# A change to a kernel

A Trainium2 kernel in raw Bass. Each change is traced through the code before it is run; then its result is given, and at the end why.

## The inputs

From the reference program:

~~~python
D_MODEL = 1024
BATCH = 1
SEQ = 256
DEPTH = 2
DEC_BATCH = 8
DEC_SEQ = 16
PAST_LEN = 512
CHUNK = 64
N_A = max(1, DEPTH // 2)
N_B = DEPTH - N_A
EPS = 1e-6
D_FF = 2816
PLE_DIM = 256
SSM_EXPAND = 2
D_INNER = SSM_EXPAND * D_MODEL
SSM_HEAD_DIM = 64
SSM_HEADS = D_INNER // SSM_HEAD_DIM
SSM_GROUPS = 4
SSM_HPG = SSM_HEADS // SSM_GROUPS
D_STATE = 128
CONV_W = 4
GN = SSM_GROUPS * D_STATE
CONV_DIM = D_INNER + 2 * GN
IN_A = D_INNER + CONV_DIM + SSM_HEADS
SSD_CHUNK = CHUNK
MLA_HEADS = 16
Q_LORA = 512
KV_LORA = 256
QK_NOPE = 64
QK_ROPE = 32
V_HEAD = 64
ROPE_BASE = 10000.0
ATTN_SCALE = (QK_NOPE + QK_ROPE) ** -0.5
Q_BLOCK = 128
kernel_name = 'yoco_ssd_mla_macaron_stream_step'
~~~

The reference program's inputs, by name, type and shape:

~~~text
x_prompt: float32 [1, 256, 1024]
x_sample: float32 [8, 16, 1024]
p_prompt: float32 [2, 1, 256, 256]
p_sample: float32 [2, 8, 16, 256]
state_conv: float32 [1, 8, 3, 3072]
state_ssm: float32 [1, 8, 32, 64, 128]
cache_kv_latent: float32 [8, 512, 256]
cache_k_rope: float32 [8, 512, 32]
ln_ffn1: float32 [2, 1024]
w1_gate: float32 [2, 1024, 2816]
w1_up: float32 [2, 1024, 2816]
w1_down: float32 [2, 2816, 1024]
ln_mix: float32 [2, 1024]
ln_ffn2: float32 [2, 1024]
w2_gate: float32 [2, 1024, 2816]
w2_up: float32 [2, 1024, 2816]
w2_down: float32 [2, 2816, 1024]
ln_ple: float32 [2, 1024]
w_ple_in: float32 [2, 256, 1024]
w_ple_gate: float32 [2, 1024, 1024]
a_in_proj: float32 [1, 1024, 5152]
a_conv_w: float32 [1, 4, 3072]
a_conv_b: float32 [1, 3072]
a_dt_bias: float32 [1, 32]
a_A_log: float32 [1, 32]
a_D: float32 [1, 32]
a_norm: float32 [1, 2048]
a_out_proj: float32 [1, 2048, 1024]
ln_kv: float32 [1024]
w_kv_a: float32 [1024, 288]
kv_norm: float32 [256]
kr_norm: float32 [32]
w_kv_b: float32 [256, 2048]
k_norm: float32 [64]
b_w_dq: float32 [1, 1024, 512]
b_q_norm: float32 [1, 512]
b_w_q_b: float32 [1, 512, 1536]
b_qn_nope: float32 [1, 64]
b_qn_rope: float32 [1, 32]
b_w_o: float32 [1, 1024, 1024]
~~~

## The kernel

This version passes the check below. Parts that the changes do not touch are left out, as marked.

~~~python
import concourse.bass as bass
from concourse import mybir
from contextlib import ExitStack
import numpy as np
F32 = mybir.dt.float32
F32R = mybir.dt.float32r
ALU = mybir.AluOpType
ACT = mybir.ActivationFunctionType
AX = mybir.AxisListType
P = 128
D_MODEL = 1024
SEQ, STREAMS, STEPS = 256, 8, 16
TOK = SEQ + STREAMS * STEPS
TT = TOK // P
KD = D_MODEL // P
# ... lines 16 to 20 left out
HPG = HEADS // GROUPS
CONV_W = 4
# ... lines 23 to 28 stand in the diff
SCALE = (NOPE + ROPE) ** -0.5
EPS = 1e-6
SLOTS = 4
AHEAD = 3
# ... lines 33 to 36 left out
BASE, WIDTH = {}, []
# ... lines 38 to 56 left out
def build(nc, T):
    ctx = ExitStack()
    with ctx:
        def sb(name, shape, dt=F32, c=ctx):
            return c.enter_context(nc.sbuf_tensor(name, shape, dt))
        def sem(name):
            return ctx.enter_context(nc.semaphore(name))
        h = sb("h", [P, KD, TOK])
        xh = sb("xh", [P, KD, TOK], F32R)
        xl = sb("xl", [P, KD, TOK], F32R)
        raw = sb("raw", [P, SLOTS, 1024])
        whi = sb("whi", [P, SLOTS, 1024], F32R)
        wlo = sb("wlo", [P, SLOTS, 1024], F32R)
        gains = sb("gains", [P, NORMS + 1, KD])
        ident = sb("ident", [P, P])
        ones = sb("ones", [P, P])
        std = sb("std", [P, TOK])
        rstd = sb("rstd", [P, 2, TOK])
# ... lines 75 to 81 stand in the diff
            tg = sb("tg", [P, 2, TOK], F32, ffn)
            tu = sb("tu", [P, 2, TOK], F32, ffn)
        XPW = 3 + SEQ + STREAMS * (3 + STEPS)
# ... lines 85 to 132 left out
        with ExitStack() as mla:
            lowA = sb("lowA", [P, 4096], F32, mla)
            lowB = sb("lowB", [P, 4096], F32, mla)
            lowC = sb("lowC", [P, 2048], F32, mla)
            Qs = sb("Qs", [P, STREAMS, MH, STEPS], F32, mla)
            with ExitStack() as split:
                wk = sb("wk", [P, 2, MH * NOPE], F32, split)
            wkl = sb("wkl", [P, 2, MH * NOPE], F32R, mla)
            wkh = sb("wkh", [P, 2, MH * NOPE], F32R, mla)
            wv = sb("wv", [P, 2, MH * VH], F32, mla)
# ... lines 143 to 149 stand in the diff
            krow = sb("krow", [P, TT, QD], F32, mla)
            rsc = sb("rsc", [P, TT, 8], F32, mla)
# ... lines 152 to 169 stand in the diff
        knf = kn[:, :, :].rearrange("p s c -> p (s c)")
        def q_rows(e):
            return knf[:, 384 * (e % 3):384 * (e % 3) + 384].rearrange("p (h d) -> p h d", h=4)
        def q_rope(e):
# ... lines 174 to 191 stand in the diff
        blk = sem("blk")
        x_ld = [sem(f"x_ld{i}") for i in range(2)]
        row_std = sem("row_std")
        const_ld = sem("const_ld")
        filled = sem("filled")
# ... lines 197 to 272 left out
        past_hi = sem("past_hi")
        past_lo = sem("past_lo")
        past_ps = sem("past_ps")
        past_sq = sem("past_sq")
        past_sum = sem("past_sum")
        past_std = sem("past_std")
# ... lines 279 to 291 stand in the diff
        cqn_ready = sem("cqn_ready")
        cq_turn_ps = sem("cq_turn_ps")
# ... lines 294 to 298 left out
        gq_ready = sem("gq_ready")
# ... lines 300 to 302 left out
        q_kept = sem("q_kept")
        w_ld = sem("w_ld")
# ... lines 305 to 308 left out
        key_rows_ready = sem("key_rows_ready")
# ... lines 310 to 314 left out
        p_masked = sem("p_masked")
        p_max_ready = sem("p_max_ready")
        p_exp_ready = sem("p_exp_ready")
        p_ready = sem("p_ready")
        pt_ps = sem("pt_ps")
        pt_ev = sem("pt_ev")
        po_ps = sem("po_ps")
# ... lines 322 to 334 stand in the diff
        mask_ld = sem("mask_ld")
        block = ctx.enter_context(nc.Block())
        MIX, PI, PG, KV, DQ, QB, WO = (BASE[x] for x in ("mix", "pi0", "pg0", "kv", "dq", "qb", "wo"))
        PIN_BANK, PG_BANK = (4, 5, 6, 0, 1, 2, 3, 4), (5, 6, 0, 1)
        KV_BANK = (2, 3, 5)
        ITEMS = 6
        EX_BANK = (0, 1, 4, 5)
        UNITS = 2 * STREAMS
# ... lines 343 to 363 left out
        def tiles(t, w=P):
            return slice(t * w, (t + 1) * w)
# ... lines 366 to 371 stand in the diff
            return (tg, tu, rstd)[k // 2][:, k % 2, :] if k < 6 else sqt[:, :] if k == 6 else sqacc[:, 1, :]
        def samp(t):
            return t[:, SAMP0:XPW].rearrange("p (s t) -> p s t", s=STREAMS)
        @block.sync
        def _(sp):
            sp.dma_start(h[:, 0:4, :], T["x"][:, 0:4, :]).then_inc(x_ld[0], 16)
# ... lines 378 to 387 left out
        def _(pool):
            c = [KD]
            def step(ins):
                c[0] += 1
                ins.then_inc(sq_step, 1)
                pool.wait_ge(sq_step, c[0])
# ... lines 394 to 451 left out
            pool.dma_start(T["kvl"], ckv[:, :, :]).then_inc(out_st, 16)
            pool.dma_start(T["kr"], krow[:, :, NOPE:QD]).then_inc(out_st, 16)
# ... lines 454 to 460 stand in the diff
            pool.wait_ge(gq_ready, 2)
            for e in range(4 * TT):
                t, H2, x, qr = e % TT, ROPE // 2, q_rope(e), q_rows(e)[:, :, NOPE:QD]
# ... lines 464 to 468 left out
                step(pool.tensor_tensor(qr, x, bc(cosr[:, t, :], (P, 4, ROPE), 1), ALU.mult))
                pool.tensor_tensor(qr[:, :, 0:H2], qr[:, :, 0:H2], xs_[:, :, H2:ROPE], ALU.subtract)
                pool.tensor_tensor(qr[:, :, H2:ROPE], qr[:, :, H2:ROPE], xs_[:, :, 0:H2], ALU.add).then_inc(q_rows_ready, 1)
# ... lines 472 to 525 stand in the diff
            squares(7)
            for k in range(KD):
                pool.wait_ge(h_new, 8 * NORMS + k + 1)
                pool.dma_start(T["y"][:, k, :], h[:, k, :]).then_inc(out_st, 16)
            pool.wait_ge(out_st, 16 * (3 + KD))
        @block.scalar
        def _(act):
            A = nc.scalar.activation
            c = [0]
            def step(ins):
                c[0] += 1
                ins.then_inc(act_chain, 1)
                act.wait_ge(act_chain, c[0])
            def hi_split(n, i=0):
                if n >= NBLK:
                    return
                r = n % SLOTS
                act.wait_ge(raw_loaded[r], i * 16 + 16 * (n // SLOTS + 1))
                act.wait_ge(blk, i * SLOTS + (n + 1))
                w = WIDTH[n]
                A(whi[:, r, 0:w], raw[:, r, 0:w], ACT.Copy).then_inc(hi_ready, 1)
# ... lines 547 to 771 left out
            def q_square(e):
                cg, t = divmod(e, TT)
# ... lines 774 to 777 left out
            def q_evac(e):
                cg, t = divmod(e, TT)
                act.wait_ge(q_turn_ps, e + 1)
                src = bank[6 + e % 2][0:QD, :].rearrange("p (h t) -> p h t", h=4)
                if t < 2:
                    A(Qp[0:QD, 4 * cg:4 * cg + 4, tiles(t)], src, ACT.Copy, scale=gq[0:QD, 2:3]).then_inc(q_kept, 1)
                else:
                    A(Qs[0:QD, :, 4 * cg:4 * cg + 4, :],
                      bank[6 + e % 2][0:QD, :].rearrange("p (h b q) -> p b h q", h=4, q=STEPS),
                      ACT.Copy, scale=gq[0:QD, 2:3]).then_inc(q_kept, 1)
# ... lines 788 to 794 stand in the diff
                        q_square(0)
                    if t < 2:
# ... lines 797 to 829 left out
            act.wait_ge(w_ld, 16 * 5)
            for k in range(2):
                A(wkh[:, k, :], wk[:, k, :], ACT.Copy).then_inc(wk_hi, 1)
            for v in range(4):
                act.wait_ge(vp_ps, v + 1)
# ... lines 835 to 841 stand in the diff
                    act.wait_ge(key_turn_ps, 4)
                else:
                    act.wait_ge(past_sum, w - 1)
                A(kn[:, w % 2, 0:512], bank[w % 2][:, :], ACT.Square).then_inc(past_sq, 1)
            def p_exp(x):
# ... lines 847 to 849 left out
                A(Pb[:, s, 128:384], Pb[:, s, 128:384], ACT.Exp, bias=sm[:, o + 3:o + 4], scale=SCALE,
                  accum_out=sm[:, o + 5:o + 6]).then_inc(p_exp_ready, 1)
# ... lines 852 to 854 left out
            for x in range(MH):
                if x + 1 < MH:
# ... lines 857 to 864 stand in the diff
                past_square(4 * x + 3)
# ... lines 866 to 902 stand in the diff
            for b in range(8):
                hi_split(WO + b + 3)
            act.wait_ge(blk, CRED + WO + 8)
# ... lines 906 to 911 left out
        def _(dve):
            V = nc.vector
            c = [0]
            def step(ins):
                c[0] += 1
                ins.then_inc(dve_chain, 1)
                dve.wait_ge(dve_chain, c[0])
            def lo_split(n, i=0):
                if n >= NBLK:
                    return
                r, w = n % SLOTS, WIDTH[n]
                dve.wait_ge(hi_ready, i * SLOTS + (n + 1))
                V.tensor_tensor(wlo[:, r, 0:w], raw[:, r, 0:w], whi[:, r, 0:w].bitcast(F32),
                                ALU.subtract).then_inc(lo_ready, 1)
# ... lines 926 to 1298 left out
            dve.wait_ge(w_ld, 16 * 5)
            for t in range(TT):
                dve.wait_ge(cq_std, t + 1)
                step(V.reciprocal(rsc[:, t, 4:5], rsc[:, t, 2:3]))
# ... lines 1303 to 1310 stand in the diff
                V.tensor_tensor(xl[:, k, :], bank[4 + k][:, 0:TOK], xh[:, k, :].bitcast(F32), ALU.subtract).then_inc(cq_lo, 1)
            def q_sums(e):
                o = 24 * (e % 2)
                dve.wait_ge(q_sq, e + 1)
                v = sq5[:, e % 2, 0:384].rearrange("p (h d) -> p h d", h=4)
                V.reduce_sum(sm[:, o:o + 4], v[:, :, 0:NOPE], axis=AX.X)
# ... lines 1317 to 1323 stand in the diff
                    if e == 0:
                        q_sums(0)
# ... lines 1326 to 1345 left out
            for w in range(ITEMS):
# ... lines 1347 to 1361 left out
                V.tensor_tensor(kv_[:, :, 0:NOPE], src, bc(sm[:, o + 16:o + 24], (P, 8, NOPE), 2), ALU.mult).then_inc(key_rows_ready, 1)
            dve.wait_ge(ex_ps, ITEMS)
            for k in range(2):
                dve.wait_ge(wk_hi, k + 1)
# ... lines 1366 to 1376 stand in the diff
                dve.wait_ge(qk_ps, x + 1)
                if x >= 2:
                    dve.wait_ge(pt_ps, x - 1)
                V.tensor_tensor(Pb[:, s, 0:384], bank[4 + s][:, 0:384], mk, ALU.add).then_inc(p_masked, 1)
                dve.wait_ge(p_masked, x + 1)
# ... lines 1382 to 1388 left out
            for x in range(MH):
# ... lines 1390 to 1394 left out
                V.tensor_scalar(Pb[:, s, 0:128], Pb[:, s, 0:128], sm[:, o + 6:o + 7], None, ALU.mult)
                V.tensor_scalar(Pb[:, s, 128:384], Pb[:, s, 128:384], sm[:, o + 7:o + 8], None, ALU.mult).then_inc(p_ready, 1)
                for i in range(4):
# ... lines 1398 to 1447 stand in the diff
                                ALU.subtract).then_inc(ol_ready, 1)
            for b in range(8):
                lo_split(WO + b + 3)
                dve.wait_ge(blk, CRED + WO + b + 1)
                V.tensor_tensor(h[:, b, :], h[:, b, :], bank[2 + b % 4][:, 0:TOK], ALU.add).then_inc(h_new, 1)
# ... lines 1453 to 1458 left out
        def _(pe):
            M = nc.tensor.matmul
# ... lines 1461 to 1823 left out
            pe.wait_ge(key_rows_ready, ITEMS)
            def p_scores(x):
                if x >= 2:
                    pe.wait_ge(p_masked, x - 1)
# ... lines 1828 to 1833 stand in the diff
                    pe.wait_ge(past_lo, b + 1)
                if w >= 2:
# ... lines 1836 to 1845 left out
            for x in range(MH):
# ... lines 1847 to 1850 left out
                pe.wait_ge(p_ready, x + 1)
                for j in range(3):
                    ins = nc.tensor.transpose(bank[6][:, tiles(j)], Pb[:, x % 2, tiles(j)], ident[:, :])
                ins.then_inc(pt_ps, 1)
                past_expand(4 * x + 2)
# ... lines 1856 to 1861 stand in the diff
                M(o[:, 128:256], v0, PT[:, 128:256], start=True, stop=False)
                M(o[:, 128:256], v1, PT[:, 256:384], start=False, stop=True).then_inc(po_ps, 1)
                past_expand(4 * x + 3)
            pe.wait_ge(wkT_ld, 64)
            pe.wait_ge(ol_ready, MH // 2)
            pe.wait_ge(past_sq, 8 * STREAMS)
            for j in range(8):
                if j >= 4:
                    pe.wait_ge(qc_ev, j - 3)
                for k in range(2):
                    for hh in range(2):
# ... lines 1873 to 1943 stand in the diff
            for b in range(8):
                weights(WO + b)
                if b >= 4:
                    pe.wait_ge(h_new, 48 + b - 3)
                product(bank[2 + b % 4][:, 0:TOK], (WO + b) % SLOTS, 0, KD, *X, True, True).then_inc(blk, 1)
# ... lines 1949 to 1954 left out
def kernel(**inp):
    import concourse.bacc as bacc
    from concourse.bass_utils import run_bass_kernel_spmd
    A = {k: np.asarray(v) for k, v in inp.items()}
# ... lines 1959 to 1961 left out
        b0 = BASE[stage] + first
# ... lines 1963 to 1967 left out
        down, at = tile_blocks(A[f"w{s}_down"][l]), [0, 8, 15, 22]
# ... lines 1969 to 1991 left out
    for cg in range(4):
# ... lines 1993 to 2002 left out
    arr = {"stream": stream, "x": feat(both(A["x_prompt"], A["x_sample"]))}
# ... lines 2004 to 2024 left out
    arr["cos"] = np.tile(np.cos(ang_).astype(f32), 2).reshape(TT, P, -1).transpose(1, 0, 2)
    arr["sin"] = np.tile(np.sin(ang_).astype(f32), 2).reshape(TT, P, -1).transpose(1, 0, 2)
# ... lines 2027 to 2035 left out
    diag = np.where((cl // 64) <= (row // 64), 0.0, -1e30).astype(f32)
    arr["mk"] = np.concatenate([diag, np.zeros((P, P), f32), diag], 1)
# ... lines 2038 to 2044 stand in the diff
    T = {}
    sent = {}
    for name, a in arr.items():
        sent[f"in_{name}"] = np.ascontiguousarray(a)
        T[name] = nc.dram_tensor(f"in_{name}", a.shape, F32, kind="ExternalInput").ap()
    for name, shape in outs.items():
        T[name] = nc.dram_tensor(f"out_{name}", shape, F32, kind="ExternalOutput").ap()
# ... lines 2052 to 2065 left out
    return tuple(np.ascontiguousarray(o) for o in outs_)
~~~

## The check

Each version is built for the chip and then run in the instruction-level simulator with its race detector on. The run must end, and the outputs must be finite and agree with the reference within bounds. A version can fail by a data race, a semaphore race, a deadlock, NaN or inf, wrong values, a read of memory that it has not written, or a refusal by the build. The simulator fills memory that was never written with NaN and refuses most reads of bytes that still belong to an earlier tile.

## Change 1, to the kernel above

~~~diff
--- before.py
+++ after.py
@@ -23,6 +23,7 @@
 CONV_DIM = D_INNER + 2 * GROUPS * N
 KC = CONV_DIM // P
 PAST = 512
+KEYS = PAST + STEPS
 MH, NOPE, ROPE, VH = 16, 64, 32, 64
 QD = NOPE + ROPE
 Q_LORA, KV_LORA = 512, 256
@@ -75,7 +76,8 @@
         sqt = sb("sqt", [P, TOK])
         sqacc = sb("sqacc", [P, 2, TOK])
         rows = sb("rows", [P, 2, TT])
-        bank = [ctx.enter_context(nc.psum_tensor(f"bank{i}", [P, 512], F32)) for i in range(8)]
+        pair = [ctx.enter_context(nc.psum_tensor(f"pair{i}", [P, 2, 512], F32)) for i in range(4)]
+        bank = [pair[i // 2][:, i % 2, :] for i in range(8)]
         with ExitStack() as ffn:
             ah = sb("ah", [P, KF, TOK], F32R, ffn)
             al = sb("al", [P, KF, TOK], F32R, ffn)
@@ -143,7 +145,7 @@
             with ExitStack() as emb:
                 phi = sb("phi", [P, 2, TOK], F32R, emb)
                 plo = sb("plo", [P, 2, TOK], F32R, emb)
-            cTh = sb("cTh", [P, 2, 2, PAST], F32R, mla)
+            cTh = sb("cTh", [P, 2, 2, KEYS], F32R, mla)
             ckv = sb("ckv", [P, TT, KV_LORA], F32, mla)
             cT = sb("cT", [P, 2, TOK], F32, mla)
             krT = sb("krT", [P, TOK], F32, mla)
@@ -152,18 +154,21 @@
             cosr = sb("cosr", [P, TT, ROPE], F32, mla)
             sinr = sb("sinr", [P, TT, ROPE], F32, mla)
             with ExitStack() as split:
-                cTb = sb("cTb", [P, 2, 2, PAST], F32, split)
-            cTl = sb("cTl", [P, 2, 2, PAST], F32R, mla)
+                cTb = sb("cTb", [P, 2, 2, KEYS], F32, split)
+            cTl = sb("cTl", [P, 2, 2, KEYS], F32R, mla)
             sq5 = sb("sq5", [P, 2, 512], F32, mla)
             rsn = sb("rsn", [P, MH], F32, mla)
             kn = sb("kn", [P, 2, 8 * QD], F32, mla)
             Pb = sb("Pb", [P, 2, 640], F32, mla)
             gq = sb("gq", [P, 3], F32, mla)
-            gr = sb("gr", [P, ROPE], F32, mla)
-            sm = sb("sm", [P, 128], F32, mla)
+            sm = sb("sm", [P, 96], F32, mla)
         Kp = lowA[:, :].rearrange("p (h t) -> p h t", h=MH)
         wkT = lowA[:, :].rearrange("p (h c) -> p h c", h=MH)
-        QC = lowB[:, :].rearrange("p (k b h q) -> p k b h q", k=2, b=STREAMS, h=MH)
+        OL = lowB[:, :].rearrange("p (k b h q) -> p k b h q", k=2, b=STREAMS, h=MH)
+        QCh = whi[:, :, :].rearrange("p s c -> p (s c)").rearrange("p (k b h q) -> p k b h q", k=2, b=STREAMS, h=MH)
+        QCl = wlo[:, :, :].rearrange("p s c -> p (s c)").rearrange("p (k b h q) -> p k b h q", k=2, b=STREAMS, h=MH)
+        PTs = lowA[:, 0:2560].rearrange("p (s k q) -> p s k q", s=2, k=5)
+        craw = lowA[:, 2560:3584].rearrange("p (k t) -> p k t", k=2)
         Qp = lowB[:, :].rearrange("p (h t) -> p h t", h=MH)
         cnat = lowC[:, :].rearrange("p (s k c) -> p s k c", s=2, k=4)
         Vp = lowC[:, :].rearrange("p (k c) -> p k c", k=2)
@@ -174,18 +179,22 @@
             return knf[:, 1152 + 128 * (e % 2):1280 + 128 * (e % 2)].rearrange("p (h d) -> p h d", h=4)
         q_sin = knf[:, 1408:1536].rearrange("p (h d) -> p h d", h=4)
         PT = rstd[:, :, :].rearrange("p a t -> p (a t)")[:, 0:640]
-        ol = std[:, 0:KV_LORA]
-        rbn = sqt[:, 0:2 * P].rearrange("p (g t) -> p g t", g=2)
+        gr = sq5[:, 1, 480:512]
+        rsT = std
+        rsT2 = sqt
         ksq = sqacc[:, :, :].rearrange("p a t -> p (a t)")[:, 0:STREAMS * 4 * MH].rearrange(
-            "p (b s h) -> p b s h", b=STREAMS, s=4)
-        krTb = ckv[:, 0:2, :].rearrange("p a c -> p (a c)")
+            "p (s b h) -> p s b h", b=STREAMS, s=4)
+        vnew = ckv[:, 0:2, :]
         cqr = lowC[:, 0:TT * Q_LORA].rearrange("p (t c) -> p t c", t=TT)
         qgr = Pb[:, 0, 0:Q_LORA]
-        mk = krTb[:, 0:TOK]
+        mk = ckv[:, 0:2, :].rearrange("p a c -> p (a c)")[:, 0:TOK]
         praw = cTb[:, 0, :, 0:TOK]
         kvg = kn[:, 0, 0:KV_LORA + ROPE]
-        rq = sq5
-        rk = kn
+        kraw = sq5[:, :, :].rearrange("p a c -> p (a c)")[0:3 * ROPE, 0:KEYS]
+        def q_stack(b):
+            return (xh if b < STREAMS // 2 else xl)[:, 2 * (b % 4):2 * (b % 4) + 2, SEQ:TOK]
+        def k_stack(b):
+            return wkh[0:3 * ROPE, b % 2, 0:KEYS]
         raw_loaded = [sem(f"raw_loaded{i}") for i in range(4)]
         hi_ready = sem("hi_ready")
         lo_ready = sem("lo_ready")
@@ -279,13 +288,14 @@
         past_rstd = sem("past_rstd")
         wkT_ld = sem("wkT_ld")
         qc_ps = sem("qc_ps")
+        qc_hi = sem("qc_hi")
         qc_ev = sem("qc_ev")
-        new_rq = sem("new_rq")
-        new_rt = sem("new_rt")
-        new_rk = sem("new_rk")
-        rq_ready = sem("rq_ready")
-        rt_done = sem("rt_done")
-        rk_ready = sem("rk_ready")
+        stack_hi = sem("stack_hi")
+        stack_lo = sem("stack_lo")
+        rs_turn_ps = sem("rs_turn_ps")
+        rs_ev = sem("rs_ev")
+        rs_st = sem("rs_st")
+        rk_ld = [sem(f"rk_ld{i}") for i in range(2)]
         s_added = sem("s_added")
         cq_ready = sem("cq_ready")
         cq_std = sem("cq_std")
@@ -322,13 +332,11 @@
         oh_ready = sem("oh_ready")
         ol_ready = sem("ol_ready")
         c_ld = [sem(f"c_ld{i}") for i in range(2)]
-        kr_ld = sem("kr_ld")
+        rope_ld = sem("rope_ld")
         cn_ld = [sem(f"cn_ld{i}") for i in range(2)]
         sc_ps = sem("sc_ps")
         s_max_ready = sem("s_max_ready")
         s_exp_ready = sem("s_exp_ready")
-        s_out_ready = sem("s_out_ready")
-        s_turn_ps = sem("s_turn_ps")
         s_out_kept = sem("s_out_kept")
         s_head_ps = sem("s_head_ps")
         out_st = sem("out_st")
@@ -366,6 +374,14 @@
         def bc(ap, shape, axis):
             return ap.unsqueeze(axis).broadcast_to(shape)
         acs_rows = nc.dram_tensor("acs_rows", (HEADS, TOK), F32, kind="Internal").ap()
+        rs_rows = nc.dram_tensor("rs_rows", (STREAMS, MH, KEYS), F32, kind="Internal").ap()
+        kr_rows = nc.dram_tensor("kr_rows", (ROPE, STREAMS * STEPS), F32, kind="Internal").ap()
+        def rs_past(b0, b1, at, n):
+            return bass.AP(rs_rows.tensor, b0 * MH * KEYS + at, [[KEYS, MH * (b1 - b0)], [1, n]])
+        def rs_spread(u):
+            return bass.AP(rs_rows.tensor, u * (MH // 2) * KEYS, [[KEYS, MH // 2], [0, STEPS], [1, KEYS]])
+        def kr_spread(b):
+            return bass.AP(kr_rows.tensor, b * STEPS, [[0, 3], [STREAMS * STEPS, ROPE], [1, STEPS]])
         def acs_spread(g, t):
             return bass.AP(acs_rows.tensor, HPG * g * TOK + t * P, [[0, P], [TOK, HPG], [1, P]])
         def sq_in(k):
@@ -454,7 +470,7 @@
             squares(5)
             pool.wait_ge(blk, CRED + DQ)
             pool.dma_start(qgr, T["qgr"]).then_inc(w_ld, 16)
-            pool.dma_start(gr[:], T["gr"]).then_inc(w_ld, 16)
+            pool.dma_start(gr, T["gr"]).then_inc(w_ld, 16)
             pool.dma_start(gq[:, 0:2], T["gq"]).then_inc(w_ld, 16)
             pool.dma_start(wk[:], T["wk"]).then_inc(w_ld, 16)
             pool.dma_start(wv[:], T["wv"]).then_inc(w_ld, 16)
@@ -472,54 +488,75 @@
             pool.wait_ge(out_st, 16 * 3)
             pool.wait_ge(cT_ready, 1)
             pool.dma_start(mk, T["mk"]).then_inc(mask_ld, 16)
+            pool.dma_start(kr_rows, krT[NOPE:QD, SEQ:TOK]).then_inc(rope_ld, 16)
+            pool.memset(Pb[:, :, KEYS:640], 0.0).then_inc(filled, 1)
+            pool.wait_ge(rs_ev, 1)
+            pool.dma_start(bass.AP(rs_rows.tensor, PAST, [[KEYS, MH], [MH * KEYS, STREAMS], [1, STEPS]]),
+                           rsT2[0:MH, P:2 * P]).then_inc(rs_st, 16)
+            pool.wait_ge(stack_hi, 2)
+            for x in (xh, xl):
+                for r in range(2):
+                    pool.dma_start(x[ROPE * r:ROPE * r + ROPE, :, SEQ:TOK], x[NOPE:QD, :, SEQ:TOK]).then_inc(rope_ld, 16)
             for b in range(STREAMS):
                 if b >= 2:
                     pool.wait_ge(past_ps, 8 * (b - 1))
-                pool.dma_start(cTb[:, b % 2, :, :], T["cacheT"][b]).then_inc(c_ld[b % 2], 16)
+                pool.dma_start(cTb[:, b % 2, :, 0:PAST], T["cacheT"][b]).then_inc(c_ld[b % 2], 16)
+            pool.wait_ge(rs_ev, 2)
+            pool.dma_start(rs_past(0, 6, 0, 3 * P), rsT[0:6 * MH, :]).then_inc(rs_st, 16)
+            pool.dma_start(rs_past(0, 6, 3 * P, P), rsT2[0:6 * MH, 0:P]).then_inc(rs_st, 16)
             for x in range(0, MH, MH // 4):
                 pool.wait_ge(qk_ps, x + MH // 4)
                 pool.dma_start(wkT[0:QD, x:x + MH // 4], T["wkT"][:, x:x + MH // 4]).then_inc(wkT_ld, 16)
-            def past_latent(b):
+            def past_keys(b):
                 if b < 2:
                     pool.wait_ge(past_ps, 8 * (STREAMS - 1 + b))
+                    pool.dma_start(cTb[:, b, :, 0:PAST], T["cacheT"][b]).then_inc(c_ld[b], 16)
                 else:
-                    pool.wait_ge(sc_ps, 2 * (b - 1))
-                pool.dma_start(cTb[:, b % 2, :, :], T["cacheT"][b]).then_inc(c_ld[b % 2], 16)
-                if b < 2:
-                    pool.wait_ge(po_ps, MH)
+                    pool.wait_ge(qc_ps, 8)
+                    pool.wait_ge(past_lo, STREAMS + b)
+                    pool.dma_start(craw, T["cacheT"][b]).then_inc(c_ld[b % 2], 16)
+            def past_rope(b):
+                if b:
+                    pool.wait_ge(stack_lo, 2 + b)
                 else:
-                    pool.wait_ge(po_ps, MH + 2 * (b - 1))
+                    pool.wait_ge(rope_ld, 80)
+                pool.dma_start(kraw[:, 0:PAST], T["krcT"][b]).then_inc(rope_ld, 16)
+                pool.dma_start(kraw[:, PAST:KEYS], kr_spread(b)).then_inc(rope_ld, 16)
+            def past_values(b):
+                pool.wait_ge(po_ps, MH + 2 * max(b - 1, 0))
                 pool.dma_start(cnat[:, b % 2], T["cache"][b]).then_inc(cn_ld[b % 2], 16)
-            def past_rope(b):
-                if b == 0:
-                    pool.wait_ge(p_masked, MH)
-                    pool.memset(krTb[:, :], 0.0).then_inc(filled, 1)
-                    pool.wait_ge(filled, 5)
-                else:
-                    pool.wait_ge(sc_ps, 2 * b)
-                pool.dma_start(krTb[NOPE:QD], T["krcT"][b]).then_inc(kr_ld, 16)
-            past_latent(0)
+                pool.dma_start(vnew[0:STEPS, b % 2, :], ckv[STEPS * b:STEPS * b + STEPS, 2, :]).then_inc(cn_ld[b % 2], 16)
+            def past_rstd_rows(u):
+                if u >= 2:
+                    pool.wait_ge(s_added, u - 1)
+                pool.dma_start(kn[:, u % 2, 0:KEYS], rs_spread(u)).then_inc(rk_ld[u % 2], 16)
+            past_keys(0)
             past_rope(0)
-            pool.wait_ge(key_rows_ready, ITEMS)
-            for g in range(2):
-                pool.tensor_copy(rq[:, 0, tiles(g)].rearrange("p (h q) -> p h q", h=8),
-                                 bc(rsn[:, 8 * g:8 * g + 8], (P, 8, STEPS), 2)).then_inc(new_rq, 1)
-            pool.wait_ge(past_rstd, 1)
-            for u in range(UNITS):
-                b, g = divmod(u, 2)
-                if u == 0:
-                    pool.wait_ge(new_rt, 1)
-                if u >= 2:
-                    pool.wait_ge(rt_done, u - 1)
-                for st in range(4):
-                    ins = pool.tensor_copy(rq[:, u % 2, tiles(st)].rearrange("p (h q) -> p h q", h=8),
-                                           bc(ksq[:, b, st, 8 * g:8 * g + 8], (P, 8, STEPS), 2))
-                ins.then_inc(rq_ready, 1)
-                if b + 1 < STREAMS:
-                    if g == 0:
-                        past_latent(b + 1)
-                    else:
-                        past_rope(b + 1)
+            past_keys(1)
+            pool.wait_ge(rs_st, 16 * 3)
+            pool.wait_ge(past_sum, 8 * STREAMS)
+            past_rstd_rows(0)
+            past_rstd_rows(1)
+            pool.wait_ge(p_masked, MH)
+            pool.memset(vnew, 0.0).then_inc(filled, 1)
+            pool.wait_ge(filled, 6)
+            past_values(0)
+            past_values(1)
+            pool.wait_ge(rs_ev, 3)
+            pool.dma_start(rs_past(6, 8, 0, 3 * P), rsT[0:2 * MH, :]).then_inc(rs_st, 16)
+            pool.dma_start(rs_past(6, 8, 3 * P, P), rsT2[0:2 * MH, 0:P]).then_inc(rs_st, 16)
+            past_rope(1)
+            for u in range(2, UNITS):
+                b = u // 2
+                if u % 2 == 0:
+                    past_keys(b)
+                    past_rope(b)
+                if u == 12:
+                    pool.wait_ge(rs_st, 16 * 5)
+                past_rstd_rows(u)
+                if u % 2:
+                    past_values(b)
+            pool.wait_ge(cn_ld[1], 32 * 4)
             pool.wait_ge(cn_ld[1], 16 * 4)
             squares(6)
             pool.dma_start(praw, T["p"][1]).then_inc(p_ld, 16)
@@ -788,7 +825,8 @@
             act.wait_ge(gq_ready, 1)
             for cg in range(4):
                 for b in range(2):
-                    hi_split(QB + 2 * cg + b + 3)
+                    if QB + 2 * cg + b + 3 < WO:
+                        hi_split(QB + 2 * cg + b + 3)
                 for t in range(TT):
                     e = 3 * cg + t
                     if e == 0:
@@ -835,7 +873,7 @@
                 A(Vp[:, v // 2, 512 * (v % 2):512 * (v % 2) + 512], bank[4 + v][:, :], ACT.Copy).then_inc(vp_ev, 1)
             def past_split(b):
                 act.wait_ge(c_ld[b % 2], 16 * (b // 2 + 1))
-                A(cTh[:, b % 2], cTb[:, b % 2], ACT.Copy).then_inc(past_hi, 1)
+                A(cTh[:, b % 2, :, 0:PAST], cTb[:, b % 2, :, 0:PAST], ACT.Copy).then_inc(past_hi, 1)
             def past_square(w):
                 act.wait_ge(past_ps, w + 1)
                 if w < 2:
@@ -857,8 +895,23 @@
                     p_exp(x + 1)
                 past_square(4 * x)
                 past_square(4 * x + 1)
+                if x == 1:
+                    act.wait_ge(rs_turn_ps, 1)
+                    A(rsT2[0:MH, P:2 * P], bank[2][0:MH, 0:P], ACT.Copy).then_inc(rs_ev, 1)
                 act.wait_ge(pt_ps, x + 1)
                 A(PT[:, 0:384], bank[6][:, 0:384], ACT.Copy).then_inc(pt_ev, 1)
+                if x in (2, 4):
+                    y = (xh, xl)[x // 4]
+                    act.wait_ge(q_kept, 12)
+                    A(y[NOPE:QD, :, SEQ:TOK], Qs[NOPE:QD, 2 * x - 4:2 * x, :, :].rearrange("p b h q -> p (b h q)").rearrange(
+                        "p (k c) -> p k c", k=KD), ACT.Copy).then_inc(stack_hi, 1)
+                if x == MH - 2:
+                    act.wait_ge(past_sum, 48)
+                    A(ksq[:, :, 0:6], ksq[:, :, 0:6], ACT.Sqrt, bias=EPS, scale=1.0 / NOPE).then_inc(past_std, 1)
+                if x == MH - 1:
+                    act.wait_ge(rs_turn_ps, 2)
+                    A(rsT[0:6 * MH, :], bank[2][0:6 * MH, 0:3 * P], ACT.Copy)
+                    A(rsT2[0:6 * MH, 0:P], bank[2][0:6 * MH, 3 * P:4 * P], ACT.Copy).then_inc(rs_ev, 1)
                 if x % 2 and 2 <= x // 2 + 1 < STREAMS:
                     past_split(x // 2 + 1)
                 past_square(4 * x + 2)
@@ -866,37 +919,61 @@
                 if x % 2:
                     act.wait_ge(po_ps, x + 1)
                     A(xh[:, x // 2, 0:SEQ], bank[7 if x // 2 % 2 else 3][:, 0:SEQ], ACT.Copy).then_inc(oh_ready, 1)
+            def keys_split(b):
+                s = b % 2
+                act.wait_ge(c_ld[s], 16 * (STREAMS // 2 + b // 2 + 1))
+                if b >= 2:
+                    act.wait_ge(sc_ps, 2 * b - 2)
+                A(cTh[:, s, :, 0:PAST], craw if b >= 2 else cTb[:, s, :, 0:PAST], ACT.Copy)
+                A(cTh[:, s, :, PAST:KEYS], cT[:, :, SEQ + STEPS * b:SEQ + STEPS * b + STEPS], ACT.Copy).then_inc(past_hi, 1)
+                act.wait_ge(rope_ld, 80 + 32 * (b + 1))
+                A(k_stack(b), kraw, ACT.Copy).then_inc(stack_hi, 1)
             act.wait_ge(past_sum, 8 * STREAMS)
-            A(ksq[:], ksq[:], ACT.Sqrt, bias=EPS, scale=1.0 / NOPE).then_inc(past_std, 1)
+            A(ksq[:, :, 6:8], ksq[:, :, 6:8], ACT.Sqrt, bias=EPS, scale=1.0 / NOPE).then_inc(past_std, 1)
+            keys_split(0)
             for j in range(8):
                 act.wait_ge(qc_ps, j + 1)
                 for k in range(2):
-                    ins = A(QC[:, k, :, 2 * j:2 * j + 2, :],
+                    ins = A(QCh[:, k, :, 2 * j:2 * j + 2, :],
                             bank[j % 4][:, tiles(k, 2 * P)].rearrange("p (h b q) -> p b h q", h=2, b=STREAMS), ACT.Copy)
-                ins.then_inc(qc_ev, 1)
-            act.wait_ge(new_rt, 1)
-            A(rbn[:, :, :], bank[4][:, 0:2 * P].rearrange("p (g t) -> p g t", g=2), ACT.Copy).then_inc(new_rk, 1)
-            def s_rstd(u):
-                act.wait_ge(rt_done, u + 1)
+                ins.then_inc(qc_hi, 1)
+            act.preload_act_table(ACT.Exp)
+            act.wait_ge(rs_turn_ps, 3)
+            act.wait_ge(rs_st, 16 * 3)
+            A(rsT[0:2 * MH, :], bank[4][0:2 * MH, 0:3 * P], ACT.Copy)
+            A(rsT2[0:2 * MH, 0:P], bank[4][0:2 * MH, 3 * P:4 * P], ACT.Copy).then_inc(rs_ev, 1)
+            def s_exp(u):
+                s, o = u % 2, 64 + 8 * (u % 2)
+                act.wait_ge(s_max_ready, u + 1)
+                A(Pb[:, s, 0:KEYS], Pb[:, s, 0:KEYS], ACT.Exp, bias=sm[:, o + 2:o + 3], scale=SCALE,
+                  accum_out=sm[:, o + 4:o + 5]).then_inc(s_exp_ready, 1)
+            def s_turned(u):
+                b, g = divmod(u, 2)
+                act.wait_ge(pt_ps, MH + u + 1)
+                if g == 0 and b >= 2:
+                    act.wait_ge(po_ps, MH + 2 * b - 2)
+                A(PTs[:, b % 2, 0:4, tiles(g)], bank[6].rearrange("p (k q) -> p k q", k=4), ACT.Copy)
+                A(PTs[:, b % 2, 4, tiles(g)], bank[0][:, 0:P], ACT.Copy).then_inc(pt_ev, 1)
+            def s_latent(n):
+                b, k = divmod(n, 2)
+                act.wait_ge(po_ps, MH + n + 1)
+                A(OL[:, k, b, :, :], bank[1 if k else 7][:, 0:256].rearrange("p (h q) -> p h q", h=MH),
+                  ACT.Copy).then_inc(s_out_kept, 1)
+            s_exp(0)
+            keys_split(1)
+            for u in range(UNITS):
                 if u >= 2:
-                    act.wait_ge(s_added, u - 1)
-                A(rk[:, u % 2, 0:512], bank[3][:, :], ACT.Copy).then_inc(rk_ready, 1)
-            def s_exp(u):
-                b = u // 2
-                act.wait_ge(s_max_ready, u + 1)
-                s, o = u % 2, 64 + 8 * (u % 2)
-                A(Pb[:, s, 0:PAST], Pb[:, s, 0:PAST], ACT.Exp, bias=sm[:, o + 2:o + 3], scale=SCALE, accum_out=sm[:, o + 4:o + 5])
-                new = Pb[:, s, PAST + 16 * b:PAST + 16 * b + 16]
-                A(new, new, ACT.Exp, bias=sm[:, o + 2:o + 3], scale=SCALE, accum_out=sm[:, o + 5:o + 6]).then_inc(s_exp_ready, 1)
-            s_rstd(0)
-            s_exp(0)
-            for u in range(UNITS):
-                act.wait_ge(pt_ps, MH + u + 1)
-                A(PT[:, 0:512], bank[6][:, :], ACT.Copy)
-                A(PT[:, 512:640], bank[0][:, 0:P], ACT.Copy).then_inc(pt_ev, 1)
+                    s_latent(u - 2)
                 if u + 1 < UNITS:
-                    s_rstd(u + 1)
                     s_exp(u + 1)
+                s_turned(u)
+                if u % 2 == 0 and 2 <= u // 2 + 2 < STREAMS:
+                    keys_split(u // 2 + 2)
+            act.wait_ge(sc_ps, UNITS)
+            for b in range(AHEAD):
+                hi_split(WO + b)
+            for n in range(UNITS - 2, UNITS):
+                s_latent(n)
             for x in range(MH // 2):
                 act.wait_ge(s_head_ps, x + 1)
                 A(xh[:, x, SEQ:TOK], bank[x % 2][:, 0:P], ACT.Copy).then_inc(oh_ready, 1)
@@ -1303,8 +1380,8 @@
                 V.scalar_tensor_tensor(out=cqr[:, t, :], in0=cqr[:, t, :], scalar=rsc[:, t, 4:5], in1=qgr,
                                        op0=ALU.mult, op1=ALU.mult).then_inc(cqn_ready, 1)
             V.tensor_tensor(gq[:, 2:3], gq[:, 0:1], gq[:, 1:2], ALU.mult).then_inc(gq_ready, 1)
-            V.tensor_tensor(cosr[:], cosr[:], bc(gr[:], (P, TT, ROPE), 1), ALU.mult)
-            V.tensor_tensor(sinr[:], sinr[:], bc(gr[:], (P, TT, ROPE), 1), ALU.mult).then_inc(gq_ready, 1)
+            V.tensor_tensor(cosr[:], cosr[:], bc(gr, (P, TT, ROPE), 1), ALU.mult)
+            V.tensor_tensor(sinr[:], sinr[:], bc(gr, (P, TT, ROPE), 1), ALU.mult).then_inc(gq_ready, 1)
             dve.wait_ge(gq_ready, 2)
             for k in range(4):
                 dve.wait_ge(cq_hi, k + 1)
@@ -1317,7 +1394,8 @@
                 V.reduce_sum(sm[:, o + 4:o + 8], v[:, :, NOPE:QD], axis=AX.X).then_inc(q_sum, 1)
             for cg in range(4):
                 for b in range(2):
-                    lo_split(QB + 2 * cg + b + 3)
+                    if QB + 2 * cg + b + 3 < WO:
+                        lo_split(QB + 2 * cg + b + 3)
                 for t in range(TT):
                     e, s = 3 * cg + t, (3 * cg + t) % 2
                     o = 24 * s
@@ -1366,11 +1444,12 @@
                 V.tensor_tensor(wkl[:, k, :], wk[:, k, :], wkh[:, k, :].bitcast(F32), ALU.subtract).then_inc(wk_lo, 1)
             def past_split(b):
                 dve.wait_ge(past_hi, b + 1)
-                V.tensor_tensor(cTl[:, b % 2], cTb[:, b % 2], cTh[:, b % 2].bitcast(F32), ALU.subtract).then_inc(past_lo, 1)
+                V.tensor_tensor(cTl[:, b % 2, :, 0:PAST], cTb[:, b % 2, :, 0:PAST], cTh[:, b % 2, :, 0:PAST].bitcast(F32),
+                                ALU.subtract).then_inc(past_lo, 1)
             def past_sums(w):
                 b, st, g = w // 8, w // 2 % 4, w % 2
                 dve.wait_ge(past_sq, w + 1)
-                V.reduce_sum(ksq[:, b, st, 8 * g:8 * g + 8], kn[:, w % 2, 0:512].rearrange("p (h d) -> p h d", h=8),
+                V.reduce_sum(ksq[:, st, b, 8 * g:8 * g + 8], kn[:, w % 2, 0:512].rearrange("p (h d) -> p h d", h=8),
                              axis=AX.X).then_inc(past_sum, 1)
             def p_max(x):
                 s, o = x % 2, 48 + 8 * (x % 2)
@@ -1398,50 +1477,65 @@
                     past_sums(4 * x + i)
                     if i == 1 and x % 2 and 2 <= x // 2 + 1 < STREAMS:
                         past_split(x // 2 + 1)
+                    if x == MH - 2 and i < 3:
+                        dve.wait_ge(past_std, 1)
+                        V.reciprocal(ksq[:, :, 2 * i:2 * i + 2], ksq[:, :, 2 * i:2 * i + 2]).then_inc(past_rstd, 1)
+                    if x == 6 and i in (1, 3):
+                        y = (xh, xl)[i // 2]
+                        dve.wait_ge(rope_ld, 80)
+                        V.tensor_tensor(y[NOPE:QD, :, SEQ:TOK],
+                                        Qs[NOPE:QD, 4 * (i // 2):4 * (i // 2) + 4, :, :].rearrange("p b h q -> p (b h q)").rearrange(
+                                            "p (k c) -> p k c", k=KD), y[NOPE:QD, :, SEQ:TOK].bitcast(F32),
+                                        ALU.subtract).then_inc(stack_lo, 1)
                 if x % 2:
                     dve.wait_ge(oh_ready, x // 2 + 1)
                     V.tensor_tensor(xl[:, x // 2, 0:SEQ], bank[7 if x // 2 % 2 else 3][:, 0:SEQ],
                                     xh[:, x // 2, 0:SEQ].bitcast(F32), ALU.subtract).then_inc(ol_ready, 1)
-            dve.wait_ge(past_std, 1)
-            V.reciprocal(ksq[:], ksq[:]).then_inc(past_rstd, 1)
+            def keys_split(b):
+                s = b % 2
+                new = slice(SEQ + STEPS * b, SEQ + STEPS * b + STEPS)
+                dve.wait_ge(past_hi, STREAMS + b + 1)
+                V.tensor_tensor(cTl[:, s, :, 0:PAST], craw if b >= 2 else cTb[:, s, :, 0:PAST], cTh[:, s, :, 0:PAST].bitcast(F32),
+                                ALU.subtract)
+                V.tensor_tensor(cTl[:, s, :, PAST:KEYS], cT[:, :, new], cTh[:, s, :, PAST:KEYS].bitcast(F32),
+                                ALU.subtract).then_inc(past_lo, 1)
+                lo = slice(ROPE, 2 * ROPE)
+                dve.wait_ge(stack_hi, 2 + b + 1)
+                V.tensor_tensor(k_stack(b)[lo, :], kraw[lo, :], k_stack(b)[lo, :].bitcast(F32), ALU.subtract).then_inc(stack_lo, 1)
+            dve.wait_ge(past_std, 2)
+            V.reciprocal(ksq[:, :, 6:8], ksq[:, :, 6:8]).then_inc(past_rstd, 1)
+            keys_split(0)
+            for j in range(8):
+                dve.wait_ge(qc_hi, j + 1)
+                for k in range(2):
+                    ins = V.tensor_tensor(QCl[:, k, :, 2 * j:2 * j + 2, :],
+                                          bank[j % 4][:, tiles(k, 2 * P)].rearrange("p (h b q) -> p b h q", h=2, b=STREAMS),
+                                          QCh[:, k, :, 2 * j:2 * j + 2, :].bitcast(F32), ALU.subtract)
+                ins.then_inc(qc_ev, 1)
             def s_max(u):
-                b, g = divmod(u, 2)
                 s, o = u % 2, 64 + 8 * (u % 2)
+                p, r = (t[:, s, 0:KEYS].rearrange("p (a t) -> p a t", a=2) for t in (Pb, kn))
                 dve.wait_ge(pt_ps, MH + max(u - 1, 0))
-                step(V.memset(Pb[:, s, PAST:640], 0.0))
-                new = slice(PAST + 16 * b, PAST + 16 * b + 16)
-                nk = slice(16 * b, 16 * b + 16)
-                if u == 0:
-                    dve.wait_ge(new_rk, 1)
-                dve.wait_ge(rk_ready, u + 1)
+                dve.wait_ge(rk_ld[s], 16 * (u // 2 + 1))
                 dve.wait_ge(sc_ps, u + 1)
-                V.tensor_tensor(Pb[:, s, 0:PAST], bank[2][:, :], rk[:, s, 0:512], ALU.mult)
-                step(V.tensor_tensor(Pb[:, s, new], bank[5][:, nk], rbn[:, g, nk], ALU.mult))
-                V.tensor_tensor(Pb[:, s, 0:PAST], Pb[:, s, 0:PAST], bank[4][:, :], ALU.add)
-                V.tensor_tensor(Pb[:, s, new], Pb[:, s, new], bank[5][:, P + 16 * b:P + 16 * b + 16], ALU.add).then_inc(s_added, 1)
+                step(V.tensor_tensor(p, pair[1][:, :, 0:KEYS // 2], r, ALU.mult))
+                V.tensor_tensor(p, p, pair[2][:, :, 0:KEYS // 2], ALU.add).then_inc(s_added, 1)
                 dve.wait_ge(s_added, u + 1)
-                V.reduce_max(sm[:, o:o + 1], Pb[:, s, 0:PAST], axis=AX.X)
-                step(V.reduce_max(sm[:, o + 1:o + 2], Pb[:, s, new], axis=AX.X))
-                step(V.tensor_tensor(sm[:, o + 3:o + 4], sm[:, o:o + 1], sm[:, o + 1:o + 2], ALU.max))
-                V.tensor_scalar(sm[:, o + 2:o + 3], sm[:, o + 3:o + 4], -SCALE, None, ALU.mult).then_inc(s_max_ready, 1)
-            def s_latent(u):
-                b, g = divmod(u, 2)
-                dve.wait_ge(s_turn_ps, u + 1)
-                V.tensor_copy(QC[:, :, b, 8 * g:8 * g + 8, :],
-                              bank[1][:, 0:256].rearrange("p (k h q) -> p k h q", k=2, h=8)).then_inc(s_out_kept, 1)
+                step(V.reduce_max(sm[:, o:o + 1], Pb[:, s, 0:KEYS], axis=AX.X))
+                V.tensor_scalar(sm[:, o + 2:o + 3], sm[:, o:o + 1], -SCALE, None, ALU.mult).then_inc(s_max_ready, 1)
             s_max(0)
+            keys_split(1)
             for u in range(UNITS):
-                o = 64 + 8 * (u % 2)
+                s, o = u % 2, 64 + 8 * (u % 2)
                 dve.wait_ge(s_exp_ready, u + 1)
-                step(V.tensor_tensor(sm[:, o + 6:o + 7], sm[:, o + 4:o + 5], sm[:, o + 5:o + 6], ALU.add))
-                step(V.reciprocal(sm[:, o + 7:o + 8], sm[:, o + 6:o + 7]))
-                if u:
-                    s_latent(u - 1)
+                step(V.reciprocal(sm[:, o + 5:o + 6], sm[:, o + 4:o + 5]))
+                V.tensor_scalar(Pb[:, s, 0:KEYS], Pb[:, s, 0:KEYS], sm[:, o + 5:o + 6], None, ALU.mult).then_inc(p_ready, 1)
                 if u + 1 < UNITS:
                     s_max(u + 1)
-                dve.wait_ge(po_ps, MH + u + 1)
-                V.tensor_scalar(ol[:, :], bank[7][:, 256:512], sm[:, o + 7:o + 8], None, ALU.mult).then_inc(s_out_ready, 1)
-            s_latent(UNITS - 1)
+                if u % 2 == 0 and 2 <= u // 2 + 2 < STREAMS:
+                    keys_split(u // 2 + 2)
+            for b in range(AHEAD):
+                lo_split(WO + b)
             for x in range(MH // 2):
                 dve.wait_ge(oh_ready, MH // 2 + x + 1)
                 V.tensor_tensor(xl[:, x, SEQ:TOK], bank[x % 2][:, 0:P], xh[:, x, SEQ:TOK].bitcast(F32),
@@ -1828,6 +1922,11 @@
                 out = bank[4 + x % 2]
                 M(out[:, 0:128], Qp[0:QD, x, 0:128], Kp[0:QD, x, 0:128], start=True, stop=True)
                 M(out[:, 128:384], Qp[0:QD, x, 128:256], Kp[0:QD, x, 0:256], start=True, stop=True).then_inc(qk_ps, 1)
+            def rs_turn(out, b0, b1):
+                for st in range(4):
+                    ins = nc.tensor.transpose(out[0:MH * (b1 - b0), tiles(st)], ksq[:, st, b0:b1, :].rearrange("p b h -> p (b h)"),
+                                              ident[:, :])
+                ins.then_inc(rs_turn_ps, 1)
             def past_expand(w):
                 b, st, g = w // 8, w // 2 % 4, w % 2
                 if w % 8 == 0:
@@ -1856,6 +1955,11 @@
                 pe.wait_ge(pt_ev, x + 1)
                 if x % 2 == 0 and x >= 4:
                     pe.wait_ge(ol_ready, x // 2 - 1)
+                if x == 0:
+                    nc.tensor.transpose(bank[2][0:MH, 0:P], rsn[:, :], ident[:, :]).then_inc(rs_turn_ps, 1)
+                elif x == MH - 1:
+                    pe.wait_ge(past_rstd, 3)
+                    rs_turn(bank[2], 0, 6)
                 o = bank[7 if x // 2 % 2 else 3][VH * (x % 2):VH * (x % 2) + VH, :]
                 v0, v1 = (Vp[:, k, VH * x:VH * x + VH] for k in range(2))
                 M(o[:, 0:128], v0, PT[:, 0:128], start=True, stop=True)
@@ -1873,71 +1977,60 @@
                         x = 2 * j + hh
                         ins = M(bank[j % 4][:, tiles(2 * k + hh)], wkT[0:QD, x, tiles(k)], Qs[0:QD, :, x, :], start=True, stop=True)
                 ins.then_inc(qc_ps, 1)
-            pe.wait_ge(new_rq, 2)
-            for g in range(2):
-                ins = nc.tensor.transpose(bank[4][:, tiles(g)], rq[:, 0, tiles(g)], ident[:, :])
-            ins.then_inc(new_rt, 1)
+            pe.wait_ge(past_rstd, 4)
+            rs_turn(bank[4], 6, 8)
+            pe.wait_ge(stack_lo, 2)
             pe.wait_ge(qc_ev, 8)
-            pe.wait_ge(new_rk, 1)
-            def s_nope(u):
+            pe.wait_ge(rs_ev, 3)
+            def s_scores(u):
                 b, g = divmod(u, 2)
+                s = b % 2
                 if g == 0:
-                    pe.wait_ge(c_ld[b % 2], 16 * (STREAMS // 2 + b // 2 + 1))
+                    pe.wait_ge(past_lo, STREAMS + b + 1)
+                    pe.wait_ge(stack_lo, 2 + b + 1)
                 if u:
                     pe.wait_ge(s_added, u)
-                for k in range(2):
-                    q = QC[:, k, b, 8 * g:8 * g + 8, :].rearrange("p h q -> p (h q)")
-                    M(bank[2][:, :], q, cTb[:, b % 2, k, :], start=k == 0, stop=k == 1)
-                    M(bank[5][:, 0:P], q, cT[:, k, SEQ:TOK], start=k == 0, stop=k == 1)
-            def s_rope(u):
-                b, g = divmod(u, 2)
-                if u:
-                    pe.wait_ge(rk_ready, u)
-                pe.wait_ge(rq_ready, u + 1)
-                for st in range(4):
-                    ins = nc.tensor.transpose(bank[3][:, tiles(st)], rq[:, u % 2, tiles(st)], ident[:, :])
-                ins.then_inc(rt_done, 1)
-                if g == 0:
-                    pe.wait_ge(kr_ld, 16 * (b + 1))
-                q = Qs[0:QD, b, 8 * g:8 * g + 8, :].rearrange("p h q -> p (h q)")
-                M(bank[4][:, :], q, krTb[0:QD, :], start=True, stop=True)
-                M(bank[5][:, P:2 * P], q, krT[0:QD, SEQ:TOK], start=True, stop=True).then_inc(sc_ps, 1)
-            def s_turn(u):
-                pe.wait_ge(s_out_ready, u + 1)
-                if u:
-                    pe.wait_ge(s_out_kept, u)
-                for k in range(2):
-                    ins = nc.tensor.transpose(bank[1][:, tiles(k)], ol[:, tiles(k)], ident[:, :])
-                ins.then_inc(s_turn_ps, 1)
-            s_nope(0)
-            s_rope(0)
+                for a in range(2):
+                    t, out = slice(264 * a, 264 * a + 264), pair[1][:, a, 0:264]
+                    for k in range(2):
+                        qh, ql = (q[:, k, b, 8 * g:8 * g + 8, :].rearrange("p h q -> p (h q)") for q in (QCh, QCl))
+                        M(out, qh, cTh[:, s, k, t], start=k == 0, stop=False)
+                        M(out, qh, cTl[:, s, k, t], start=False, stop=False)
+                        M(out, ql, cTh[:, s, k, t], start=False, stop=k == 1)
+                for a in range(2):
+                    ins = M(pair[2][:, a, 0:264], q_stack(b)[0:3 * ROPE, g, :], k_stack(b)[:, 264 * a:264 * a + 264],
+                            start=True, stop=True)
+                ins.then_inc(sc_ps, 1)
+            def s_values(n):
+                b, c = divmod(n, 2)
+                pe.wait_ge(pt_ev, MH + 2 * b + 2)
+                pe.wait_ge(cn_ld[b % 2], 32 * (b // 2 + 1))
+                if b:
+                    pe.wait_ge(s_out_kept, n - 1)
+                for j in range(5):
+                    v = cnat[:, b % 2, j, tiles(c)] if j < 4 else vnew[:, b % 2, tiles(c)]
+                    ins = M(bank[1 if c else 7][:, 0:256], v, PTs[:, b % 2, j, :], start=j == 0, stop=j == 4)
+                ins.then_inc(po_ps, 1)
+            s_scores(0)
             for u in range(UNITS):
-                b = u // 2
                 if u + 1 < UNITS:
-                    s_nope(u + 1)
-                if u:
-                    s_turn(u - 1)
-                pe.wait_ge(s_exp_ready, u + 1)
+                    s_scores(u + 1)
+                if u >= 2:
+                    s_values(u - 2)
+                pe.wait_ge(p_ready, MH + u + 1)
+                pe.wait_ge(pt_ev, MH + u)
                 for j in range(5):
                     ins = nc.tensor.transpose(bank[6][:, tiles(j)] if j < 4 else bank[0][:, 0:P], Pb[:, u % 2, tiles(j)], ident[:, :])
                 ins.then_inc(pt_ps, 1)
-                if u + 1 < UNITS:
-                    s_rope(u + 1)
-                pe.wait_ge(pt_ev, MH + u + 1)
-                if u % 2 == 0:
-                    pe.wait_ge(cn_ld[b % 2], 16 * (b // 2 + 1))
-                for j in range(5):
-                    ins = M(bank[7][:, 256:512], PT[:, tiles(j)], cnat[:, b % 2, j, :] if j < 4 else ckv[:, 2, :],
-                            start=j == 0, stop=j == 4)
-                ins.then_inc(po_ps, 1)
-            s_turn(UNITS - 1)
+            s_values(UNITS - 2)
+            s_values(UNITS - 1)
             pe.wait_ge(s_out_kept, 2 * STREAMS)
             for x in range(MH):
                 if x % 2 == 0 and x >= 4:
                     pe.wait_ge(ol_ready, MH // 2 + x // 2 - 1)
                 o = bank[x // 2 % 2][VH * (x % 2):VH * (x % 2) + VH, 0:P]
                 for k in range(2):
-                    ins = M(o, wv[:, k, VH * x:VH * x + VH], QC[:, k, :, x, :], start=k == 0, stop=k == 1)
+                    ins = M(o, wv[:, k, VH * x:VH * x + VH], OL[:, k, :, x, :], start=k == 0, stop=k == 1)
                 if x % 2:
                     ins.then_inc(s_head_ps, 1)
             pe.wait_ge(ol_ready, MH)
@@ -2038,7 +2131,7 @@
     cache = A["cache_kv_latent"]
     arr["cache"] = cache.reshape(STREAMS, 4, P, KV_LORA).transpose(0, 2, 1, 3)
     arr["cacheT"] = cache.reshape(STREAMS, PAST, 2, P).transpose(0, 3, 2, 1)
-    arr["krcT"] = A["cache_k_rope"].transpose(0, 2, 1)
+    arr["krcT"] = np.tile(A["cache_k_rope"].transpose(0, 2, 1), (1, 3, 1))
     outs = {"y": (P, KD, TOK), "ssm_p": (GROUPS, P, 512), "ssm_s": (GROUPS, P, STREAMS, 512),
             "conv": (P, KC, 27), "kvl": (P, TT, KV_LORA), "kr": (P, TT, ROPE)}
     nc = bacc.Bacc("TRN2", target_bir_lowering=False, num_devices=1)
~~~

### Trace

1. Hunks in order.
- `KEYS` = 528. `pair` holds four two-bank PSUM tensors, and `bank[i]` becomes a view of them.
- `cTh`, `cTb`, `cTl` widen to 528. `gr` moves into `sq5[:, 1, 480:512]`, and `sm` shrinks to 96.
- New views: `OL` on lowB, `QCh`/`QCl` on whi/wlo, `PTs`/`craw` on lowA, `rsT`/`rsT2` on std/sqt, `vnew`/`mk` on ckv, `kraw` on sq5, stacks on xh/xl and wkh.
- Semaphores: `qc_hi`, `stack_hi`, `stack_lo`, `rs_turn_ps`, `rs_ev`, `rs_st`, `rk_ld`, `rope_ld` are new; the `new_*`, `rq_*`, `s_turn_ps` family goes.
- DRAM scratch `rs_rows`, `kr_rows` with spreading access patterns.
- Pool: a rewritten load schedule, `past_keys`, `past_rope`, `past_values`, `past_rstd_rows`.
- ACT: query stacks, two-part Sqrt, `keys_split`, `s_turned`, `s_latent`, late WO splits.
- DVE: partial reciprocals, low parts, `QCl`, a paired-bank `s_max`, probabilities normalised before the transpose.
- PE: `rs_turn`, split-precision `s_scores`, `s_values`. Host: `krcT` tiled three times.

2. Space and extents. `cTh` and its kin grow by 2·2·16·4 = 256 bytes each, which is small. `craw` spans 1024 columns, `PTs` 2·5·256 = 2560, so together they end at 3584 of 4096. The highest `sm` column is 72+23 = 95, below 96. `kraw` is 528 of 1024 columns on 96 partitions. Each fits.

3. Query stack. Are the three row groups consistent? ACT writes the rounded part to rows 64:96 of xh at x=2 (streams 0:4) and of xl at x=4 (streams 4:8). Pool waits `stack_hi` 2 and copies rows 64:96 to 0:32 and 32:64. DVE waits `rope_ld` 80 (one `kr_rows` DMA plus four copies, 5·16) and overwrites 64:96 with the remainder. Query rows are hi, hi, lo; key rows are hi, lo, hi. The sum is hi·hi + hi·lo + lo·hi. Column block 2·(b%4)+g holds heads 8g to 8g+7 of stream b. Correct.

4. Key slot reuse. For b=2, ACT waits `sc_ps` 2, the end of stream 0's two units, before rewriting slot 0. For b=7 it waits 12, the end of stream 5. For b=0, `past_sum` 64 follows every `past_expand`, so `wkh` and `cTh` are free. Closed.

5. Rstd rows. `rs_st` reaches 16 from the new keys and 48 after two DMAs for streams 0:6. ACT waits 48 before rewriting `rsT`, `rsT2`. Units 0 to 11 read rows of streams 0 to 5; at u=12 Pool waits 80. Slot reuse in `kn` waits `s_added` u-1. That holds at u=2 (1) and at u=15 (14).

6. Pb padding. DVE's memset of the tail is gone; Pool now zeroes `Pb[:, :, KEYS:640]` once and increments `filled` to 5. Does anything order that with PE's first transpose of columns 512:640? Pool waits `filled` 6 before it issues `past_rope(1)`. ACT's `keys_split(1)` waits `rope_ld` 144, DVE's `keys_split(1)` waits `stack_hi` 4, and DVE's first tail `p_ready` comes after it. PE waits `p_ready` 17. The chain is complete.

7. Tail banks. Scores use banks 2 to 5, transposes 6 and 0, values 7 and 1. `s_scores(u)` waits `s_added` u before rewriting pairs 1 and 2. `s_values(n)` waits `s_out_kept` n-1 before rewriting the bank of n-2. The bank 6 transpose of unit u waits `pt_ev` MH+u. No overlap appears here.

8. Pool's load order, by hand. Before the loop: `past_keys(0)`, `past_rope(0)`, `past_keys(1)`, rstd rows 0 and 1, `past_values(0)`, `past_values(1)`, rstd stores, `past_rope(1)`. The loop is `for u in range(2, UNITS): b = u // 2`. At u=2, b=1, and `if u % 2 == 0` runs `past_keys(1)` and `past_rope(1)` again. At u=3, `past_values(1)` runs again. At u=4, b=2; at u=14, b=7. So stream 1 is loaded twice. Do other counts expect two loads? The end wait `cn_ld[1], 32 * 4` covers streams 1, 3, 5, 7 once each, while the program issues 5·32 = 160. They do not.

9. Is the second `past_keys(1)` held back? Its branch for b<2 waits `past_ps` 8·8 = 64, already satisfied by the first call, then writes `cTb[:, 1, :, 0:PAST]`. ACT's `keys_split(1)` reads those bytes after `c_ld[1]` 80, and DVE reads them for `cTl`. Pool waits on neither `past_hi` 10 nor `past_lo` 10 before this write, nor on `c_ld[1]` 80, so both the earlier DMA's write and the two reads are unordered with it. The Trainium skill's DMA page (DMA: Bandwidth & Descriptors) says two DMAs through one engine or queue are not ordered without a wait on the completion semaphore, so the queue gives no cover.

10. Second `past_rope(1)`: it waits `stack_lo` 3, which the first call already needed. It rewrites `kraw[:, 0:PAST]` and `kraw[:, PAST:KEYS]`, while ACT's `A(k_stack(1), kraw)` and DVE's subtraction read them after `rope_ld` 144. The wait that would protect them is `stack_lo` 4, and it is not made. The same bytes land, yet the accesses are unordered.

11. The counts. `rope_ld` 144 can be met by a mix of four DMAs, and `c_ld[1]` 80 by shares of two loads, the hazard that page gives for two DMAs on one semaphore. `keys_split(3)` waits `c_ld[1]` 16·6 = 96, which the duplicate supplies, so it can read `craw` before stream 3 lands. `s_values` for stream 3 waits `cn_ld[1]` 64, supplied by the second `past_values(1)`. No wait becomes unreachable, since extra increments only satisfy waits early; a hang does not follow.

12. Weighing. The duplicate at u=2 is issued on every schedule, and its first action is the unordered write to `cTb` slot 1, before or beside ACT's reads. The semaphore ambiguity follows from the same calls at the later waits, and wrong values from stream 3 later still. The forecast is a data race on `cTb` or `kraw`, with a semaphore race as the nearest alternative.

Verdict before the run: it fails with a data race (chance of passing: 4 in 100).

### Result

The version deadlocked.

~~~text
DeadlockException: Deadlock detected!
simulate(): machine quiescent with 53 timeline(s) still parked — deadlock:
  core 0 I-10988: parked on SemWait { wait: SyncWait { sync_type: semaphore, id: 191, ant_name: Some("past_lo"), wait_mode: sem_ge_imm, wait_value: Some(1), wait_reg: None }, receive_overhead_ns: 29 }
  core 0 I-11007:
~~~

## Trying a fix

The message, cut after its first entry, shows a wait for `past_lo` 1: PE's `past_expand(0)`. That count needs DVE's split, ACT's `past_hi` and a `c_ld[0]` load of stream 0. Pool stands earlier, at the new `pool.wait_ge(rs_ev, 1)`. ACT gives that count at x=1 only after `past_square(4)`, which needs `past_ps` 5 from the parked PE. The new `stack_hi` 2 wait, answered at x=4, would close the same circle. Streams 0 and 1 must be loaded before the first wait. Stream 2 must also precede the second, since ACT splits it at x=3; the copies must still arrive for DVE's x=6. Placing both waits inside the load loop supplies this. Steps 8 to 11 already found a hidden slip, stream 1's second loads; guards mend it.

~~~diff
--- before.py
+++ after.py
@@ -491,15 +491,17 @@
             pool.dma_start(kr_rows, krT[NOPE:QD, SEQ:TOK]).then_inc(rope_ld, 16)
             pool.memset(Pb[:, :, KEYS:640], 0.0).then_inc(filled, 1)
-            pool.wait_ge(rs_ev, 1)
-            pool.dma_start(bass.AP(rs_rows.tensor, PAST, [[KEYS, MH], [MH * KEYS, STREAMS], [1, STEPS]]),
-                           rsT2[0:MH, P:2 * P]).then_inc(rs_st, 16)
-            pool.wait_ge(stack_hi, 2)
-            for x in (xh, xl):
-                for r in range(2):
-                    pool.dma_start(x[ROPE * r:ROPE * r + ROPE, :, SEQ:TOK], x[NOPE:QD, :, SEQ:TOK]).then_inc(rope_ld, 16)
             for b in range(STREAMS):
                 if b >= 2:
                     pool.wait_ge(past_ps, 8 * (b - 1))
                 pool.dma_start(cTb[:, b % 2, :, 0:PAST], T["cacheT"][b]).then_inc(c_ld[b % 2], 16)
+                if b == 1:
+                    pool.wait_ge(rs_ev, 1)
+                    pool.dma_start(bass.AP(rs_rows.tensor, PAST, [[KEYS, MH], [MH * KEYS, STREAMS], [1, STEPS]]),
+                                   rsT2[0:MH, P:2 * P]).then_inc(rs_st, 16)
+                if b == 3:
+                    pool.wait_ge(stack_hi, 2)
+                    for x in (xh, xl):
+                        for r in range(2):
+                            pool.dma_start(x[ROPE * r:ROPE * r + ROPE, :, SEQ:TOK], x[NOPE:QD, :, SEQ:TOK]).then_inc(rope_ld, 16)
             pool.wait_ge(rs_ev, 2)
             pool.dma_start(rs_past(0, 6, 0, 3 * P), rsT[0:6 * MH, :]).then_inc(rs_st, 16)
@@ -549,5 +551,5 @@
             for u in range(2, UNITS):
                 b = u // 2
-                if u % 2 == 0:
+                if u % 2 == 0 and b >= 2:
                     past_keys(b)
                     past_rope(b)
@@ -555,5 +557,5 @@
                     pool.wait_ge(rs_st, 16 * 5)
                 past_rstd_rows(u)
-                if u % 2:
+                if u % 2 and b >= 2:
                     past_values(b)
             pool.wait_ge(cn_ld[1], 32 * 4)
~~~

Streams 0 and 1 now load before `rs_ev` 1, and streams 2 and 3 before `stack_hi` 2, so ACT can reach x=1 and x=4. Stream 4 is split only at x=7, after the copies that DVE wants at x=6. The guards leave one second-pass load per stream, matching `cn_ld[1]` 128 and the `rope_ld` counts. No space changes. The main risk is a race in reused tiles or banks whose earlier readers are left out, first reached now. Chance of passing: 66 in 100.

The patched version passed the check.

The run confirms that moving both waits into the load loop ends the deadlock, and the whole patched version passes; it was not run on a chip. This is a cure. The guards had no run of their own, so they are not proven singly. "Streams 0 and 1 must be loaded" rests, for stream 1, on left-out lines. Stream 2's load now follows `rs_ev` 1. The leftover `pool.wait_ge(cn_ld[1], 16 * 4)` is redundant and can go.

## Why change 1 failed

The rule is the code's own semaphore waits: Pool's queue issues in order, so a wait must not need work queued behind it. Before the change, Pool went from the `mk` load straight to the cache loads, and nothing between them waited on ACT's loop. The Trainium skill's page on debugging hangs lists an unsatisfiable set of semaphore waits as a cause, so a chip would hang too (not run).

The trace in hindsight. No step placed the two new waits against the loads behind them. Step 3 quoted `stack_hi` 2 and step 5 the new-key store, but neither asked what the wait in front of it needs before it can pass. Step 8 began "Before the loop: `past_keys(0)`", skipping the earlier `for b in range(STREAMS)` loop.

It was assumed that `rs_ev` 1 could arrive on its own. PE's transpose of `rsn` stands at `if x == 0`, after `past_expand(2)`, which needs stream 0's cache.

Step 11's "a hang does not follow" holds for the duplicate increments alone, and step 12 let it stand for the whole program. Step 12's claim that the duplicate "is issued on every schedule" is false: Pool never gets that far.

Steps 8 to 11 found a second real fault, the repeated loads of stream 1, with counts that recount correctly: 160 issued on `cn_ld[1]`, and the wait for 96 on `c_ld[1]` that the duplicate can satisfy early. The patched version skips the repeats with `b >= 2`. That fault was not run by itself, so the message it would have given is not known.

To carry over. When a change puts a wait ahead of other work on an in-order queue, follow that semaphore's producer back through each engine's program order and check that it needs none of the work queued behind the wait.
